# A change to a kernel

A Trainium2 kernel in raw Bass. Each change is traced through the code before it is run; then its result is given, and at the end why.

## The inputs

From the reference program:

~~~python
D_MODEL = 1024
BATCH = 1
SEQ = 512
DEPTH = 4
CHUNK = 64
N_META = 16
N_MIXERS = 3
N_POOL_LAYERS = (DEPTH + 2) // 3
N_DIFF_LAYERS = (DEPTH + 1) // 3
N_CONV_LAYERS = DEPTH // 3
POOL_WINDOWS = (2, 4, 8, 16)
POOL_GROUP = D_MODEL // len(POOL_WINDOWS)
DA_HEADS = 8
DA_HEAD_DIM = D_MODEL // (2 * DA_HEADS)
Q_BLOCK = 128
REL_BUCKETS = 32
REL_MAX_DIST = 128
CONV_WIDTH = 31
FFN_HIDDEN = ((8 * D_MODEL + 3 * 256 - 1) // (3 * 256)) * 256
RMS_EPS = 1e-6
LN_EPS = 1e-5
SUBLN_EPS = 1e-5
kernel_name = 'hybrid_pool_diffattn_conformer_trunk'
_drawn_inputs = setup_inputs
def setup_inputs(seed: int = 0) -> dict:
    key = jax.random.key(seed)
    ks = jax.random.split(key, 32)
    D, F = D_MODEL, FFN_HIDDEN
    return {
        'x': _normal(ks[0], (BATCH, SEQ, D), 1.0),
        'meta_tokens': _normal(ks[1], (N_META, D), 1.0),
        'norm_mix_g': 1.0 + _normal(ks[2], (DEPTH, D), 0.05),
        'norm_ffn_g': 1.0 + _normal(ks[3], (DEPTH, D), 0.05),
        'final_norm_g': 1.0 + _normal(ks[4], (D,), 0.05),
        'rel_bias_table': _normal(ks[5], (REL_BUCKETS, DA_HEADS), 0.5),
        'pool_w': _normal(ks[6], (N_POOL_LAYERS, len(POOL_WINDOWS), POOL_GROUP, POOL_GROUP), POOL_GROUP ** -0.5),
        'pool_b': _normal(ks[7], (N_POOL_LAYERS, D), 0.02),
        'pool_scale': 0.5 + _normal(ks[8], (N_POOL_LAYERS, D), 0.05),
        'attn_w_qkv': _normal(ks[9], (N_DIFF_LAYERS, D, 3 * D), D ** -0.5),
        'attn_w_o': _normal(ks[10], (N_DIFF_LAYERS, D, D), D ** -0.5),
        'attn_lambda_q1': _normal(ks[11], (N_DIFF_LAYERS, DA_HEAD_DIM), 0.1),
        'attn_lambda_k1': _normal(ks[12], (N_DIFF_LAYERS, DA_HEAD_DIM), 0.1),
        'attn_lambda_q2': _normal(ks[13], (N_DIFF_LAYERS, DA_HEAD_DIM), 0.1),
        'attn_lambda_k2': _normal(ks[14], (N_DIFF_LAYERS, DA_HEAD_DIM), 0.1),
        'attn_subln_g': 1.0 + _normal(ks[15], (N_DIFF_LAYERS, 2 * DA_HEAD_DIM), 0.05),
        'conv_w_in': _normal(ks[16], (N_CONV_LAYERS, D, 2 * D), D ** -0.5),
        'conv_b_in': _normal(ks[17], (N_CONV_LAYERS, 2 * D), 0.02),
        'conv_dw_w': _normal(ks[18], (N_CONV_LAYERS, CONV_WIDTH, D), CONV_WIDTH ** -0.5),
        'conv_dw_b': _normal(ks[19], (N_CONV_LAYERS, D), 0.02),
        'conv_ln_g': 1.0 + _normal(ks[20], (N_CONV_LAYERS, D), 0.05),
        'conv_ln_b': _normal(ks[21], (N_CONV_LAYERS, D), 0.02),
        'conv_w_out': _normal(ks[22], (N_CONV_LAYERS, D, D), D ** -0.5),
        'conv_b_out': _normal(ks[23], (N_CONV_LAYERS, D), 0.02),
        'ffn_w_gate': _normal(ks[24], (DEPTH, D, F), D ** -0.5),
        'ffn_w_up': _normal(ks[25], (DEPTH, D, F), D ** -0.5),
        'ffn_w_down': _normal(ks[26], (DEPTH, F, D), F ** -0.5),
    }
def setup_inputs(seed=0):
    import zlib
    import numpy as np
    out = dict(_drawn_inputs(seed))
    spreads = {}
    factors = {'conv_b_in': 6.062, 'conv_dw_b': 3.624, 'conv_ln_b': 6.416, 'conv_b_out': 4.35}
    for name, (base, spread) in spreads.items():
        noise = np.random.default_rng([zlib.crc32(name.encode()), seed]).standard_normal(out[name].shape)
        drawn = base * np.exp(spread * noise) if base else spread * noise
        out[name] = __import__('jax').numpy.asarray(drawn.astype(out[name].dtype))
    for name, factor in factors.items():
        out[name] = (out[name] * factor).astype(out[name].dtype)
    return out
~~~

## The kernel

This version passes the check below. Parts that the changes do not touch are left out, as marked.

~~~python
import math
from contextlib import ExitStack
import numpy as np
import concourse.bass as bass
from concourse import mybir
F32 = mybir.dt.float32
F32R = mybir.dt.float32r
I32 = mybir.dt.int32
ALU = mybir.AluOpType
ACT = mybir.ActivationFunctionType
ds = bass.ds
P = 128
D = 1024
SEQ = 512
META = 16
TOK = META + SEQ
HALF = TOK // 2
NB = D // P
# ... lines 19 to 25 left out
TAPS = 31
TENSOR_TAPS = 13
UPAD = TAPS - 1
WINDOWS = (2, 4, 8, 16)
EDGE = max(WINDOWS)
# ... lines 31 to 38 stand in the diff
FIRST0 = BAND0 + CUT - OVER + WIDE
LOW0 = FIRST0 + CUT
BANDS = LOW0 + EDGE
QT = SEQ // P
RMS_EPS, LN_EPS, SUBLN_EPS = 1e-6, 1e-5, 1e-5
LAM_INIT = 0.8 - 0.6 * math.exp(-0.3 * 1)
SLOT = 1024
# ... lines 46 to 52 left out
SUB = SLOT // 2
# ... lines 54 to 62 left out
(ROW_MIX, ROW_FFN, ROW_POOL_B, ROW_POOL_S, ROW_CONV_IN, ROW_DW, ROW_DWB, ROW_LNG, ROW_LNB,
 ROW_CONV_OUT, ROW_SUBLN) = 0, 4, 8, 10, 12, 14, 45, 46, 47, 48, 49
ROWS = 50
# ... lines 66 to 117 left out
class Memory:
    def __init__(self, nc, ctx):
# ... lines 120 to 122 left out
        ctx.enter_context(nc.sbuf_tensor("arena", [P, words], F32))
# ... lines 124 to 131 left out
        self.ident = new("ident", [P, P])
# ... lines 133 to 141 left out
        self.lam_s = new("lam_s", [P, 8])
        self.neg_lam = self.lam_s[:, 4:5]
        self.sub_gain = self.lam_s[:, 5:6]
# ... lines 145 to 152 left out
        self.lam_rows = new("lam_rows", [P, 4, HEAD_DIM])
        self.lam_prod = new("lam_prod", [P, HEAD_DIM])
        self.table = new("table", [HEADS, BUCKETS])
        self.rel = new("rel", [HEADS, REL_PITCH])
        self.vec_rows = new("vec_rows", [ROWS, D])
        self.x_rows = new("x_rows", [P, TILES, D])
# ... lines 159 to 233 left out
        new = Placer(nc, y_at, end)
        self.out_rows = new("out_rows", [P, QT, D])
# ... lines 236 to 242 stand in the diff
        self.rel_once_out = sem("rel_once_out")
        self.rel_out = sem("rel_out")
# ... lines 245 to 247 left out
        self.vec_zeroed = sem("vec_zeroed")
        self.vec_ready = sem("vec_ready")
# ... lines 250 to 255 stand in the diff
        self.lo_ready = sem("lo_ready")
        self.tile_used = sem("tile_used")
        self.h_ready = sem("h_ready")
# ... lines 259 to 292 left out
        self.turned = sem("turned")
# ... lines 294 to 339 left out
def wait(eng, sem, value):
    if not (isinstance(value, int) and value <= 0):
        eng.wait_ge(sem, value)
# ... lines 343 to 363 left out
def trunk(nc, a, out):
    cols, first = plan()
    tiles = len(cols)
    ctx = ExitStack()
# ... lines 368 to 373 stand in the diff
        bands_dram = nc.dram_tensor("bands_scratch", [P, 4, BANDS], F32, kind="Internal").ap()
        rel_dram = nc.dram_tensor("rel_scratch", [HEADS, P, REL_PITCH], F32, kind="Internal").ap()
        def vec_col(row, block):
            return m.vec[:, ds(block * ROWS + row, 1)]
        def blk(t, d, t0=0, n=TOK):
            return t[:, ds(d * TOK + t0, n)]
# ... lines 380 to 386 left out
        def raw_of(kind, c0, c1):
            at = 2 * SLOT * (kind == "up")
            return raw_flat[:, at + c0 * SUB:at + c1 * SUB]
        def x_blocks(low, hw):
            t = m.x_low if low else m.x_high
# ... lines 392 to 401 left out
            return 16 * (first[f"part{layer}"] // 4 + 1 + min(q // 2, MID_PARTS) + pair_of(layer, q) + 1)
        def matrix_of(layer, q, kind):
            return 2 * pair_of(layer, q) + (kind == "up")
# ... lines 405 to 415 stand in the diff
                              (ROW_LNB, "conv_ln_b"), (ROW_CONV_OUT, "conv_b_out")):
                n = a[name].shape[0]
# ... lines 418 to 424 stand in the diff
                sp.dma_start(m.w_raw[:, slot, at_col:at_col + width].rearrange("p (k c) -> p k c", k=src.shape[1]),
                             src).then_inc(raw_in[slot], 16)
            def free(off, i, per):
                if off >= SLOTS:
                    sp.wait_ge(s.lo_ready, off + i * per - SLOTS + 1)
# ... lines 430 to 435 left out
            def load_pairs(name, w0, w1, n):
                t0 = first[name]
                with sp.Fori(0, n // 2) as i:
# ... lines 439 to 441 left out
            def load_out(name, w, split, per_round):
                t0 = first[name]
                per = per_round * len(split)
                with sp.Fori(0, NB // per_round) as i:
# ... lines 446 to 450 left out
            def load_ffn(layer):
                wg, wu, wd = (a[name][layer] for name in ("ffn_w_gate", "ffn_w_up", "ffn_w_down"))
                part0, down0 = first[f"part{layer}"], first[f"down{layer}"]
                def load_product_pair(i, q):
                    f0 = HEAD_F + 2 * q
                    for slot, (w, f) in enumerate(((wg, f0 + 1), (wg, f0), (wu, f0 + 1), (wu, f0))):
                        if q in (0, 2 * MID_PARTS):
                            sp.wait_ge(s.lo_ready, i * 4 + (part0 + 2 * q + slot + 1))
                        else:
                            sp.wait_ge(s.op_lo, i * 12 + 3 * (2 * pair_of(layer, q) - 1 + slot // 2))
                        load(slot, 0, 4, columns(w, 0, D, i * (4 * P) + f * P), 0, SLOT)
                def load_part(i, j):
                    for c in range(4):
                        if j == 0:
                            free(part0 + c, 0, 4)
                        else:
                            sp.wait_ge(s.op_lo, i * 12 + 3 * (2 * pair_of(layer, 2 * j) - 1 + c // 2))
# ... lines 468 to 471 left out
                with sp.Fori(0, MID_PARTS) as i:
# ... lines 473 to 477 left out
                for d in range(NB):
                    if d < 4:
                        sp.wait_ge(s.op_lo, 3 * (2 * pair_of(layer, FFN_PAIRS) - 1 + d // 2))
# ... lines 481 to 483 left out
            load_pool("pool0", 0)
            for n, name in enumerate(("attn_lambda_q1", "attn_lambda_k1", "attn_lambda_q2", "attn_lambda_k2")):
                sp.dma_start(m.lam_rows[:, n, :], a[name].to_broadcast([P, HEAD_DIM])).then_inc(s.lam_in, 16)
            with nc.allow_non_contiguous_dma(reason="256 values, once"):
                sp.dma_start(m.table[:, :], a["rel_bias_table"].rearrange("b h -> h b")).then_inc(s.table_in, 16)
# ... lines 489 to 491 left out
            with sp.Fori(0, HEADS) as i:
# ... lines 493 to 503 left out
            sp.wait_ge(s.tile_used, tiles)
            sp.dma_start(m.gain_rows[:, :], a["final_norm_g"].rearrange("(o n) -> o n", o=1).to_broadcast([P, D]))\
                .then_inc(s.gain_in, 16)
            for i in range(QT):
                sp.wait_ge(s.out_ready, i + 1)
                sp.dma_start(out[0, i * P:(i + 1) * P, :], m.out_rows[:, i, :]).then_inc(s.out_done, 16)
            sp.wait_ge(s.out_done, 16 * QT)
        @block.gpsimd
        def _(pool):
            pool.memset(m.vec_rows[:, :], 0.0).then_inc(s.vec_zeroed, 1)
# ... lines 514 to 545 left out
            def sum_squares(r, hn):
                wait(pool, s.token_sums, r)
                wait(pool, s.rstd_sums, spreads(r))
                if r not in SUMS_OF_SQUARES:
                    pool.wait_ge(s.h_ready, NB * hn + 1)
                pool.memset(m.sumsq[:, :], 0.0)
                pool.drain()
                with pool.Fori(0, NB) as d:
# ... lines 554 to 556 left out
                    else:
                        pool.wait_ge(s.h_ready, d + (NB * hn + 1))
# ... lines 559 to 561 left out
                    pool.tensor_tensor(m.sumsq[:, :], m.sumsq[:, :], square, ALU.add).then_inc(s.sumsq_ready, 1)
# ... lines 563 to 609 left out
            with pool.Fori(0, NB - 1) as d:
                pool.wait_ge(s.cv_ready, d + 1)
                pool.tensor_tensor(m.cv_sum[:, :], m.cv_sum[:, :], blk(m.cv, d), ALU.add).then_inc(s.cv_summed, 1)
# ... lines 613 to 621 left out
        def _(pe):
# ... lines 623 to 631 left out
            def sum_tokens(r, starts=(0, 128, 256, 384, TOK - P), bank=7):
                pe.wait_ge(s.sumsq_ready, NB * (pool_sums(r) + 1))
                for n, t in enumerate(starts):
# ... lines 635 to 640 left out
            def sum_squares(r, square, between=None):
                nth = SUMS_OF_PAIRS.index(r)
                for j in range(PAIRS):
# ... lines 644 to 646 left out
                    for n, t in enumerate((0, 128, 256, 384, TOK - P)):
                        mm = pe.matmul(ps[:, 7, n * PAIRS + j:n * PAIRS + j + 1], blk(square, 2 * j, t, P),
# ... lines 649 to 656 left out
            def pool_layer(name, which, r, yn, hn):
                t0 = first[name]
                def rows_times_weights(i):
                    base = 2 * (i % 4)
                    rows = TILE_ROWS[i]
                    if i == 3 and r not in SUMS_OF_ROWS:
                        pe.wait_ge(s.rstd_ready, r + 1)
                    if i == 4:
                        pe.wait_ge(s.z_ready, TILES * which + 1)
                    for g in range(4):
# ... lines 667 to 670 left out
                        for k in range(2):
                            at = (2 * g + k) * TOK + TILE_STARTS[i]
                            for n, (y, w) in enumerate(((m.y_hi, m.w_hi), (m.y_lo, m.w_hi), (m.y_hi, m.w_lo))):
                                mm = pe.matmul(out, y[:, at:at + rows], w[:, (t0 + g) % SLOTS, k * 256:(k + 1) * 256],
                                               start=k == 0 and n == 0, stop=k == 1 and n == 2)
                        if i == TILES - 1:
                            mm.then_inc(s.tile_used, 1)
                    if i < TILES - 1:
                        mm.then_inc(s.z_done, 1)
                pe.wait_ge(s.h_ready, NB * hn)
                if r in SUMS_OF_ROWS:
                    for i in range(TILES):
                        rows_times_weights(i)
                    pe.wait_ge(s.band_ready, 1)
                else:
                    rows_times_weights(0)
                    rows_times_weights(1)
                    sum_tokens(r, TILE_STARTS)
                    for i in range(2, TILES):
                        rows_times_weights(i)
                    pe.wait_ge(s.bands_in, 16)
            def windows(d, which, hn):
                g, base = d // 2, 4 + 2 * (d % 2)
                low, high = ps[:, base, CUT:512], ps[:, base + 1, 0:WIDE]
                def z_of(i):
                    if d == 0 and i in (0, TILES - 1):
                        pe.wait_ge(s.z_ready, TILES * which + max(i + 1, TILES - 1))
                    return [t[0:TILE_ROWS[i], i, d * P:(d + 1) * P] for t in (m.z_hi, m.z_lo)]
                if d >= 2:
                    pe.wait_ge(s.h_ready, NB * hn + d - 1)
                hi, lo = z_of(0)
# ... lines 702 to 708 stand in the diff
                        mm = pe.matmul(out[:, c0:c1], z, m.bands[0:TILE_ROWS[i], g, at:at + c1 - c0],
                                       start=i == 2 and n == 0, stop=i in (1, 4) and n == 1)
                mm.then_inc(s.pooled, 1)
            def convolve(c, par):
                pe.wait_ge(s.taps_ready, c + 1)
                pe.wait_ge(s.u_lo_ready, c + 1)
                for tap in range(TENSOR_TAPS):
                    for n, (w, u) in enumerate(((m.tap_hi, m.u_hi), (m.tap_hi, m.u_lo), (m.tap_lo, m.u_hi))):
# ... lines 717 to 721 left out
            def pair_layer(name, n, e0, r, yn, hn, t0, half, conv=False, pooled=None):
                tile0 = first[name]
                def head_by_blocks():
                    if pooled is None:
                        pe.wait_ge(s.h_ready, NB * hn + 4)
# ... lines 727 to 740 left out
                def pairs(i, head, pars=range(2)):
                    for par in pars:
# ... lines 743 to 745 left out
                        elif head:
                            pe.wait_ge(s.h_ready, NB * hn + 7 + par)
                        else:
                            pe.wait_ge(s.pairs_read, i * 2 + (e0 + par - 1))
                        for c in range(2):
# ... lines 751 to 764 left out
                            if head and par == 0:
                                if c == 0:
                                    pe.wait_ge(s.h_ready, NB * (hn + 1))
# ... lines 768 to 781 left out
            def out_layer(name, hn, x_hi, x_lo, split, per_round, ready, ready0, entry, t0=0, half=HALF):
                tile0 = first[name]
                per = per_round * len(split)
                def round_of(i, head):
                    for g in range(per_round):
# ... lines 787 to 789 left out
                        else:
                            pe.wait_ge(s.h_ready, i * per_round + (NB * hn + g - 1))
# ... lines 792 to 805 left out
            def conv_out():
# ... lines 807 to 819 left out
                for g in range(NB):
                    if g >= 4:
                        pe.wait_ge(s.lo_ready, tile0 + g + 1)
                        pe.wait_ge(s.h_ready, NB * H_CONV + g - 3)
                    for k in range(NB - 2 if g < 4 else 0, NB):
                        part(g, k)
            def ffn(layer, r, yn, hn, t0=0, half=HALF, pooled=None):
# ... lines 827 to 832 left out
                def products(i, q, kind):
# ... lines 834 to 837 left out
                    def product(sub, t, bank):
                        for k in range(4):
                            at = sub * SUB + k * P
# ... lines 841 to 899 left out
                def down():
# ... lines 901 to 916 left out
                    for d in range(2, NB):
                        pe.wait_ge(s.lo_ready, down0 + d + 1)
                        if d >= 4:
                            pe.wait_ge(s.h_ready, NB * (hn + 1) + d - 3)
# ... lines 921 to 933 left out
            def project(h, par, c, k0, k1):
                head = isinstance(h, int) and h == 0
                tile0 = first["attn"]
                if k0 == 0:
                    if head and c == 0:
                        pe.wait_ge(s.h_ready, NB * H_FFN0 + 7)
# ... lines 940 to 954 left out
            def score(h, par, j):
                wait(pe, s.scores_read, h * 5 + j)
# ... lines 957 to 987 left out
            def o_sums(h):
# ... lines 989 to 992 left out
                mm.then_inc(s.turned, 1)
            def spread_factors(h):
                pe.wait_ge(s.o_diagonal, h + 1)
                pe.matmul(ps[:, 7, 0:QT * P], m.ones[:, :], m.o_diag[:, 0:QT * P], start=True, stop=True)
                pe.matmul(ps[:, 6, 0:META], m.ones[0:META, :], m.o_diag[0:META, QT * P:TOK], start=True, stop=True)\
                    .then_inc(s.turned, 1)
            def turn_rows(rows, meta):
                for i, tile in enumerate(rows):
                    pe.transpose(ps[:, 7, i * P:(i + 1) * P], tile, m.ident[:, :])
                pe.transpose(ps[:, 6, 0:P], meta, m.ident[:, :]).then_inc(s.turned, 1)
            def banks67_free(h, what):
                wait(pe, s.turned_lo, turn_number(h, what))
            def attn_out(g, k):
                tile = first["attn_out"] + g
                if k == 0:
# ... lines 1008 to 1016 left out
                    elif g >= 4:
                        pe.wait_ge(s.h_ready, NB * H_ATTN + g - 3)
# ... lines 1019 to 1023 left out
            def turn_last_weights(h):
# ... lines 1025 to 1027 left out
                pe.transpose(ps[:, 6, P:2 * P], m.weights_meta[:, :], m.ident[:, :]).then_inc(s.turned, 1)
            def attention_step(h, par, proj, mid, old):
# ... lines 1030 to 1044 left out
                if proj and isinstance(h, int) and h == 0:
                    pe.wait_ge(s.h_ready, NB * (H_FFN0 + 1))
# ... lines 1047 to 1071 left out
                if mid:
                    banks67_free(h, "w01")
                    turn_weights(h1, (0, 1)).then_inc(s.turned, 1)
# ... lines 1075 to 1086 left out
                if mid:
                    banks67_free(h, "w2")
                    turn_weights(h1, (2,)).then_inc(s.turned, 1)
            def attention_end():
# ... lines 1091 to 1105 left out
                for g in range(3):
                    attn_out(g, HEADS - 1)
                for g in range(3, NB):
# ... lines 1109 to 1124 stand in the diff
            mm.then_inc(s.rows_turned, 1)
            pe.wait_ge(s.vec_ready, 1)
            pool_layer("pool0", 0, R_POOL0, Y_POOL0, H_POOL0)
# ... lines 1128 to 1146 left out
            for hf in range(2):
                mm = pe.matmul(ps[:, 4 + hf, 0:HALF], m.ones[:, :], blk(m.cv, NB - 1, hf * HALF, HALF),
# ... lines 1149 to 1159 left out
            pe.wait_ge(s.h_ready, NB * (H_FFN3 + 1))
            for i in range(QT):
                if i == 3:
                    pe.wait_ge(s.rstd_ready, R_FINAL + 1)
                for d in range(NB):
                    col = d * TOK + META + i * P
                    mm = pe.transpose(ps[:, 2 * i + d // 4, (d % 4) * P:(d % 4 + 1) * P], m.h[:, col:col + P],
                                      m.ident[:, :])
# ... lines 1168 to 1179 left out
        def _(act):
# ... lines 1181 to 1188 left out
            def y_hi(d, hn, yn, row, t0, n):
                act.wait_ge(s.h_ready, d + (NB * hn + 1))
                act.activation(blk(m.y_hi, d, t0, n), blk(m.h, d, t0, n), ACT.Copy, scale=vec_col(row, d))\
                   .then_inc(s.y_hi_ready, 1)
            def squares(ready, ready0, src, square):
                for d in range(NB):
                    act.wait_ge(ready, ready0 + d + 1)
                    act.activation(blk(square, d), blk(src, d), ACT.Square).then_inc(s.square_ready, 1)
# ... lines 1197 to 1211 left out
            def pool_layer(name, which, r, y_in, hn, yn, row):
# ... lines 1213 to 1215 left out
                if name == "pool0":
                    act.wait_ge(s.vec_ready, 1)
                    for d in range(NB):
                        y_hi(d, H_IN, Y_POOL0, ROW_MIX + 0, 0, TOK)
                    act.wait_ge(s.band_built, 1)
                    act.activation(m.bands[:, :, 0:LOW0], m.bands_raw[:, :, :], ACT.Copy).then_inc(s.band_hi_ready, 1)
# ... lines 1222 to 1228 stand in the diff
                if name == "pool0":
                    act.wait_ge(s.band_ready, 1)
                    act.dma_start(bands_dram, m.bands[:, :, :].bitcast(F32)).then_inc(s.bands_out, 16)
                act.wait_ge(s.tok_ready, which + 1)
                for i in range(TILES):
                    if i < TILES - 1:
                        act.wait_ge(s.z_done, (TILES - 1) * which + i + 1)
                    else:
                        act.wait_ge(s.tile_used, tile0 + 4)
# ... lines 1238 to 1243 stand in the diff
                    y_hi(d, hn, yn, row, 0, TOK)
                    act.activation(blk(m.x_square, d), blk(m.h, d), ACT.Square).then_inc(s.square_ready, 1)
                if name == "pool0":
                    act.wait_ge(s.rel_ready, 1)
                    act.dma_start(rel_once, m.rel[:, :]).then_inc(s.rel_once_out, 16)
            def ffn(layer, hn, yn, row, t0=0, n=TOK):
# ... lines 1250 to 1253 left out
                def pair(f):
# ... lines 1255 to 1261 left out
                    act.activation(blk(m.hid_hi, f, t0, n), m.hid[:, 0:n], ACT.Copy).then_inc(s.hid_hi_ready, 1)
# ... lines 1263 to 1341 left out
            def exponentials(h, j):
# ... lines 1343 to 1345 left out
                for c in range(2):
                    e = act.activation(m.scores[0:rows, c, 0:keys], m.scores[0:rows, c, 0:keys], ACT.Exp,
                                       bias=m.neg_max[0:rows, c:c + 1], accum_out=m.row_sum[0:rows, 5 * c + j:5 * c + j + 1])
                e.then_inc(s.exps_ready, 1)
            def weights_hi(h, what, j0, j1):
                act.wait_ge(s.turned, turn_number(h, what) + 1)
# ... lines 1352 to 1360 left out
            def copy_rows(h):
                act.wait_ge(s.pv_done, h + 1)
                wait(act, s.o_lo_ready, h)
                wait(act, s.o_guessed, h)
# ... lines 1365 to 1368 left out
            def o_hi(h):
                act.wait_ge(s.o_normed, h + 1)
                act.activation(blk(m.o_hi, h), m.o_raw[:, :], ACT.Copy).then_inc(s.o_hi_ready, 1)
            def attention_step(h, proj, mid, old):
# ... lines 1373 to 1386 left out
                if mid:
                    act.wait_ge(s.turned, turn_number(h, "v") + 1)
# ... lines 1389 to 1406 left out
                if proj:
                    wait(act, s.scores_done, h * 5)
                    for c, (hi, x) in enumerate(((m.q_hi, m.q), (m.k_hi, m.k))):
                        act.wait_ge(s.qkv_read, h * 3 + (c + 1))
                        act.activation(hi[:, :], x[:, :], ACT.Copy).then_inc(s.qk_hi_ready, 1)
                if mid:
                    weights_hi(h, "w2", 2, 2)
                    exponentials(h1, 4)
# ... lines 1415 to 1422 stand in the diff
            for t in range(2):
                split_hi(t, 0, 0, cols[t])
            pool_layer("pool0", 0, R_POOL0, Y_POOL0, H_POOL0, Y_FFN0, ROW_FFN + 0)
            act.wait_ge(s.lam_sums, 1)
            act.activation(m.lam_s[:, 2:4], m.lam_s[:, 0:2], ACT.Exp).then_inc(s.lam_exps, 1)
# ... lines 1428 to 1441 left out
            def conv_gate(c):
                par = conv_parity[0] % 2
                conv_parity[0] += 1
                wait(act, s.conv_done, c - 1)
                for tap in range(TENSOR_TAPS):
                    for dst, w in ((m.tap_hi, m.vec_hi), (m.tap_lo, m.vec_lo)):
                        e = act.activation(dst[:, par, tap, :], m.ident[:, :], ACT.Copy,
                                           scale=w[:, ds(c * ROWS + (ROW_DW + tap), 1)].bitcast(F32))
                e.then_inc(s.taps_ready, 1)
                act.wait_ge(s.pairs_read, c + (2 * HEAD_F + 1))
                act.activation(m.cv_sig[:, :], m.cv_gate[:, :], ACT.Sigmoid, bias=vec_col(ROW_CONV_IN + 1, c))\
# ... lines 1453 to 1463 left out
            for c in range(NB):
                act.wait_ge(s.cv_scaled, c + 1)
                act.activation(blk(m.cv, c), blk(m.cv, c), ACT.Silu, scale=vec_col(ROW_LNG, c),
                               bias=vec_col(ROW_LNB, c)).then_inc(s.cv_silu_ready, 1)
                act.wait_ge(s.cv_silu_ready, c + 1)
                act.activation(blk(m.cv_hi, c), blk(m.cv, c), ACT.Copy).then_inc(s.cv_hi_ready, 1)
            def conv_out(d):
                y_hi(d, H_CONV, Y_FFN2, ROW_FFN + 2, 0, TOK)
                act.activation(blk(m.cv_square, d), blk(m.h, d), ACT.Square).then_inc(s.square_ready, 1)
# ... lines 1473 to 1477 left out
        def _(dve):
# ... lines 1479 to 1485 left out
            def y_lo(d, yn, row, t0, n):
                dve.wait_ge(s.y_hi_ready, d + (NB * yn + 1))
                dve.scalar_tensor_tensor(out=blk(m.y_lo, d, t0, n), in0=blk(m.h, d, t0, n), scalar=vec_col(row, d),
                                         in1=blk(m.y_hi, d, t0, n).bitcast(F32), op0=ALU.mult, op1=ALU.subtract)\
# ... lines 1490 to 1504 left out
            def add_squares(r, j, square):
                dve.wait_ge(s.square_ready, squares_before(r) + 2 * j + 2)
                a, b = blk(square, 2 * j), blk(square, 2 * j + 1)
                dve.tensor_tensor(a, a, b, ALU.add).then_inc(s.square_pairs, 1)
            def rstd_of(r, eps, n=5, spread=True):
                dve.wait_ge(s.token_sums, r + 1)
                sums = m.tok_x[:, 0:n] if r in SUMS_OF_ROWS else ps[:, 7, 0:n]
                if r in SUMS_OF_PAIRS:
                    sums = m.tok_x[:, 0:n]
                    dve.tensor_reduce(out=sums, in_=ps[:, 7, 0:n * PAIRS].rearrange("p (n j) -> p n j", j=PAIRS),
                                      axis=mybir.AxisListType.X, op=ALU.add)
                    dve.drain()
                e = dve.tensor_scalar(m.tok_x[:, 0:n], sums, 1.0 / D, eps, ALU.mult, ALU.add)
# ... lines 1518 to 1523 left out
                for i in range(QT):
                    dve.tensor_scalar(m.square[:, i * P:(i + 1) * P], m.ident[:, :], m.tok_r[:, i:i + 1], None,
                                      ALU.mult)
                dve.tensor_scalar(m.square[:, QT * P:TOK], m.ident[:, P - META:P], m.tok_r[:, QT:QT + 1], None,
# ... lines 1528 to 1554 left out
            def pool_layer(name, which, r, yn, hn, row):
                tile0 = first[name]
                def add_windows(d):
# ... lines 1558 to 1560 left out
                    means = ps[:, base:base + 2, :].rearrange("p b n -> p (b n)")[:, CUT:CUT + TOK]
                    dve.scalar_tensor_tensor(out=blk(m.h, d), in0=means, scalar=vec_col(ROW_POOL_S + which, d),
                                             in1=blk(m.h, d), op0=ALU.mult, op1=ALU.add).then_inc(s.h_ready, 1)
                for c in (2, 3):
                    split_lo(tile0 + c, 0, 0, cols[tile0 + c])
                if name == "pool0":
                    for d in range(NB):
                        y_lo(d, Y_POOL0, ROW_MIX + 0, 0, TOK)
                    dve.wait_ge(s.band_hi_ready, 1)
                    dve.tensor_tensor(m.bands[:, :, LOW0:BANDS], m.bands_raw[:, :, FIRST0:FIRST0 + EDGE],
# ... lines 1571 to 1576 stand in the diff
                    two = [t[0:n, i, :].rearrange("p (b n) -> p b n", b=2) for t in (m.z_lo, m.z_hi)]
                    dve.scalar_tensor_tensor(out=two[0], in0=ps[0:n, base:base + 2, :], scalar=m.tok_r[0:n, i:i + 1],
                                             in1=two[1].bitcast(F32), op0=ALU.mult, op1=ALU.subtract)\
# ... lines 1580 to 1587 left out
            def out_rounds(name, per_group, n_rounds, half, t0, bank_bias, yn, row, sets=(0, 4), early=0):
                def add(d):
# ... lines 1590 to 1593 left out
                    hd = halves(blk(m.h, d, t0, SEQ if half == SEQ else 2 * half), half)
                    if bank_bias is None:
                        e = dve.tensor_tensor(hd, banks(base, half), hd, ALU.add)
                    else:
                        e = dve.scalar_tensor_tensor(out=hd, in0=banks(base, half), scalar=vec_col(bank_bias, d),
                                                     in1=hd, op0=ALU.add, op1=ALU.add)
                    e.then_inc(s.h_ready, 1)
                def low(d):
# ... lines 1602 to 1604 left out
                rounds(name, NB, per_group, n_rounds, low, None, early, add)
            def ffn(layer, r, yn, row, t0=0, half=HALF):
# ... lines 1607 to 1611 left out
                def scaled_rows():
                    for d in range(NB):
                        e = dve.scalar_tensor_tensor(out=blk(m.x_low if d < 4 else m.x_high, d % 4, 0, n), in0=blk(m.h, d, t0, n),
                                                     scalar=vec_col(ROW_FFN + layer, d), in1=m.rstd[:, t0:t0 + n],
                                                     op0=ALU.mult, op1=ALU.mult)
                    e.then_inc(s.x_made, 1)
                def factor_lo(nth, first_t, n_t, src):
                    dve.wait_ge(s.t_hi_ready, 4 * layer + nth)
                    at = (slice(None), slice(first_t, first_t + n_t) if n_t > 1 else first_t, slice(None), slice(0, hw))
                    dve.tensor_tensor(m.t_lo[at], src, m.t_hi[at].bitcast(F32), ALU.subtract).then_inc(s.t_ready, 1)
                def factors_first():
                    low, high = x_blocks(True, hw), x_blocks(False, hw)
                    dve.wait_ge(s.x_made, 2 * layer + 1)
                    dve.tensor_tensor(low[:, 1], low[:, 1], low[:, 0], ALU.subtract)
                    factor_lo(1, B11, 1, low[:, 0])
                    factor_lo(2, B21, 2, high)
                def factors_second():
                    low, high = x_blocks(True, hw), x_blocks(False, hw)
                    dve.drain()
                    dve.tensor_tensor(high[:, 1], high[:, 1], low[:, 1], ALU.subtract)
                    dve.drain()
                    dve.tensor_tensor(high[:, 0], high[:, 0], high[:, 1], ALU.subtract)
                    dve.tensor_tensor(low[:, 0], high[:, 1], low[:, 0], ALU.subtract).then_inc(s.x_made, 1)
# ... lines 1635 to 1657 left out
                def operands_lo(i, q, kind, step):
                    mat = matrix_of(layer, q, kind)
                    c0, c1, sub = ((1, 4, 0), (2, 4, 3), (0, 2, 5))[step - 1]
                    hi, lo = ring[kind]
                    at = slice(sub * SUB, (sub + c1 - c0) * SUB)
# ... lines 1663 to 1677 left out
                def add_c11(i, q, kind):
                    dst, at = (m.gate4, 0) if kind == "gate" else (m.up4, HALF)
# ... lines 1680 to 1683 left out
                    dve.tensor_tensor(dst[:, 0:2, 0:hw], ps[:, 2:4, 0:hw], s1, ALU.add).then_inc(s.c11_ready, 1)
                def add_c22(i, q, kind):
# ... lines 1686 to 1692 left out
                    dve.tensor_tensor(dst[:, 3, 0:hw], ps[:, 5, 0:hw], two[:, 0], ALU.add).then_inc(s.c22_ready, 1)
                def add_c21(i, q, kind):
                    dst = m.gate4 if kind == "gate" else m.up4
                    dve.wait_ge(s.products, i * 28 + PRODUCTS * (matrix_of(layer, q, kind) + 1))
                    dve.tensor_tensor(dst[:, 1:3, 0:hw], ps[:, 6:8, 0:hw], two, ALU.add).then_inc(s.c21_ready, 1)
# ... lines 1698 to 1730 left out
                def add_part(i, j, c):
# ... lines 1732 to 1738 left out
                    dve.tensor_tensor(hd, src, hd, ALU.add).then_inc(s.part_read, 1)
# ... lines 1740 to 1794 left out
            def combine(h, j):
# ... lines 1796 to 1804 left out
                dve.scalar_tensor_tensor(out=w[0:rows, 0:keys], in0=m.scores[0:rows, 1, 0:keys],
                                         scalar=m.row_ratio[0:rows, 0:1], in1=m.scores[0:rows, 0, 0:keys],
                                         op0=ALU.mult, op1=ALU.add).then_inc(s.weights_ready, 1)
                if j == QT:
                    wait(dve, s.o_guessed, h)
                    dve.scalar_tensor_tensor(out=m.row_eps[:, :], in0=m.row_sum[:, 0:5], scalar=SUBLN_EPS,
                                             in1=m.row_sum[:, 0:5], op0=ALU.mult, op1=ALU.mult)
            def weights_lo(h, what, j0, j1):
# ... lines 1813 to 1815 left out
                at = (slice(None), slice(0, keys), slice(j0 * P, (j1 + 1) * P))
# ... lines 1817 to 1824 left out
            def guess_factors(h, step):
                dve.wait_ge(s.turned, turn_number(step, "sums") + 1)
                dve.scalar_tensor_tensor(out=m.o_x[:, :], in0=ps[:, 6, 0:QT + 1], scalar=1.0 / P,
                                         in1=m.row_eps[:, :], op0=ALU.mult, op1=ALU.add).then_inc(s.turned_lo, 1)
# ... lines 1829 to 1833 left out
            def norm_rows(h, step):
                dve.wait_ge(s.turned, turn_number(step, "o") + 1)
# ... lines 1836 to 1841 left out
            def o_lo(h):
                dve.wait_ge(s.o_hi_ready, h + 1)
                dve.tensor_tensor(blk(m.o_lo, h), m.o_raw[:, :], blk(m.o_hi, h).bitcast(F32), ALU.subtract)\
                   .then_inc(s.o_lo_ready, 1)
            def read_projection(h, par, c, x, scale):
                dve.wait_ge(s.tile_used, h * 4 + (first["attn"] + (1, 2, 4)[c]))
                dve.scalar_tensor_tensor(out=halves(x[:, :]), in0=banks(proj_banks(par, c), HALF), scalar=scale,
                                         in1=halves(m.rstd[:, :]), op0=ALU.mult, op1=ALU.mult)\
                   .then_inc(s.qkv_read, 1)
            def attention_step(h, par, proj, mid, old):
# ... lines 1852 to 1898 left out
                if proj:
                    read_projection(h, par, 2, m.v, 1.0)
                    for c, (lo, hi, x) in enumerate(((m.q_lo, m.q_hi, m.q), (m.k_lo, m.k_hi, m.k))):
# ... lines 1902 to 1906 left out
                    combine(h1, 4)
                if proj:
                    split_lo(t0 + 5, h, 4, SLOT)
# ... lines 1910 to 1935 stand in the diff
                                     in1=m.lam_s[:, 2:3], op0=ALU.add, op1=ALU.subtract)
            ffn(0, R_FFN0, Y_ATTN, ROW_MIX + 1)
            attention_step(0, 0, True, False, False)
# ... lines 1939 to 1952 left out
            def add_products(c, par):
                dve.wait_ge(s.conv_done, c + 1)
                dve.tensor_tensor(halves(blk(m.cv, c)), banks(4 * par + 2, HALF), halves(blk(m.cv, c)), ALU.add)\
                   .then_inc(s.cv_ready, 1)
            def conv_block(c):
# ... lines 1958 to 1967 left out
                dve.scalar_tensor_tensor(out=m.cv_u[:, UPAD:], in0=m.cv_a[:, :], scalar=vec_col(ROW_CONV_IN, c),
                                         in1=m.cv_sig[:, :], op0=ALU.add, op1=ALU.mult).then_inc(s.u_ready, 1)
                dve.drain()
                sums = (blk(m.cv, c), m.cv_odd[:, :])
                for n, tap in enumerate(range(TENSOR_TAPS, TAPS)):
                    u = m.cv_u[:, tap:tap + TOK]
                    if n == 0:
                        dve.tensor_scalar(sums[0], u, vec_col(ROW_DW + tap, c), vec_col(ROW_DWB, c), ALU.mult, ALU.add)
                    elif n == 1:
                        dve.tensor_scalar(sums[1], u, vec_col(ROW_DW + tap, c), None, ALU.mult)
                    else:
                        if n % 2 == 0:
                            dve.drain()
                        dve.scalar_tensor_tensor(out=sums[n % 2], in0=u, scalar=vec_col(ROW_DW + tap, c),
                                                 in1=sums[n % 2], op0=ALU.mult, op1=ALU.add)
# ... lines 1983 to 1989 left out
                dve.tensor_tensor(sums[0], sums[0], sums[1], ALU.add)
# ... lines 1991 to 1999 left out
            for c in range(NB):
                dve.tensor_tensor(blk(m.cv, c), blk(m.cv, c), m.cv_mean[:, :], ALU.subtract)\
# ... lines 2002 to 2012 left out
            for c in range(NB):
                dve.tensor_tensor(blk(m.cv, c), blk(m.cv, c), m.rstd[:, :], ALU.mult).then_inc(s.cv_scaled, 1)
# ... lines 2015 to 2046 left out
~~~

## The check

Each version is built for the chip and then run in the instruction-level simulator with its race detector on. The run must end, and the outputs must be finite and agree with the reference within bounds. A version can fail by a data race, a semaphore race, a deadlock, NaN or inf, wrong values, a read of memory that it has not written, or a refusal by the build. The simulator fills memory that was never written with NaN and refuses most reads of bytes that still belong to an earlier tile.

## Change 1, to the kernel above

~~~diff
--- before.py
+++ after.py
@@ -31,8 +31,9 @@
 CUT = 2 * P
 OVER = CUT - EDGE + 1
 TILES = 5
-TILE_STARTS = (0, P, OVER, OVER + P, OVER + 2 * P)
-TILE_ROWS = (P, P, P, P, TOK - OVER - 2 * P)
+LAST = 32
+TILE_STARTS = (0, P, OVER, OVER + P, TOK - LAST)
+TILE_ROWS = (P, P, P, TOK - LAST - OVER - P, LAST)
 WIDE = TOK - CUT
 BAND0 = TILE_STARTS[-1] - CUT
 BAND_N = P + EDGE
@@ -236,7 +237,6 @@
         self.gain_rows = new("gain_rows", [P, D])
 class Semaphores:
     def __init__(self, sem):
-        self.x_in = sem("x_in")
         self.vec_in = sem("vec_in")
         self.lam_in = sem("lam_in")
         self.table_in = sem("table_in")
@@ -250,6 +250,7 @@
         self.consts_ready = sem("consts_ready")
         self.rel_ready = sem("rel_ready")
         self.rows_turned = sem("rows_turned")
+        self.turned_read = sem("turned_read")
         self.lam_sums = sem("lam_sums")
         self.lam_exps = sem("lam_exps")
         self.hi_ready = sem("hi_ready")
@@ -368,6 +369,7 @@
     with ctx:
         m = Memory(nc, ctx)
         s = Semaphores(lambda name: ctx.enter_context(nc.semaphore(name)))
+        x_in = [ctx.enter_context(nc.semaphore(f"x_in{i}")) for i in range(TILES)]
         raw_in = [ctx.enter_context(nc.semaphore(f"raw_in{i}")) for i in range(SLOTS)]
         ps = ctx.enter_context(nc.psum_tensor("ps", [P, 8, 512], F32))
         rel_once = nc.dram_tensor("rel_once", [HEADS, REL_PITCH], F32, kind="Internal").ap()
@@ -405,11 +407,11 @@
         block = ctx.enter_context(nc.Block())
         @block.sync
         def _(sp):
-            sp.dma_start(m.x_rows[0:META, 0, :], a["meta_tokens"]).then_inc(s.x_in, 16)
-            sp.dma_start(m.x_rows[META:P, 0, :], a["x"][0, 0:P - META, :]).then_inc(s.x_in, 16)
+            sp.dma_start(m.x_rows[0:META, 0, :], a["meta_tokens"]).then_inc(x_in[0], 16)
+            sp.dma_start(m.x_rows[META:P, 0, :], a["x"][0, 0:P - META, :]).then_inc(x_in[0], 16)
             for i in range(1, TILES):
-                t, n = TILE_STARTS[i] - META, TILE_ROWS[i]
-                sp.dma_start(m.x_rows[0:n, i, :], a["x"][0, t:t + n, :]).then_inc(s.x_in, 16)
+                t, n = TILE_STARTS[i] - META, LAST if i == TILES - 1 else P
+                sp.dma_start(m.x_rows[0:n, i, :], a["x"][0, t:t + n, :]).then_inc(x_in[i], 16)
             sp.wait_ge(s.vec_zeroed, 1)
             for row, name in ((ROW_MIX, "norm_mix_g"), (ROW_FFN, "norm_ffn_g"), (ROW_POOL_B, "pool_b"),
                               (ROW_POOL_S, "pool_scale"), (ROW_DWB, "conv_dw_b"), (ROW_LNG, "conv_ln_g"),
@@ -418,7 +420,8 @@
                 sp.dma_start(m.vec_rows[row:row + n, :], a[name]).then_inc(s.vec_in, 16)
             sp.dma_start(m.vec_rows[ROW_CONV_IN:ROW_CONV_IN + 2, :],
                          a["conv_b_in"].rearrange("o (r n) -> (o r) n", r=2)).then_inc(s.vec_in, 16)
-            sp.dma_start(m.vec_rows[ROW_DW:ROW_DW + TAPS, :], a["conv_dw_w"][0]).then_inc(s.vec_in, 16)
+            for t, n in ((0, 16), (16, TAPS - 16)):
+                sp.dma_start(m.vec_rows[ROW_DW + t:ROW_DW + t + n, :], a["conv_dw_w"][0, t:t + n, :]).then_inc(s.vec_in, 16)
             sp.dma_start(m.vec_rows[ROW_SUBLN:ROW_SUBLN + 1, 0:P], a["attn_subln_g"]).then_inc(s.vec_in, 16)
             def load(off, i, per, src, at_col, width):
                 slot = off % SLOTS
@@ -702,7 +705,7 @@
                 pe.matmul(low, hi, m.bands[:, g, FIRST0:FIRST0 + CUT], start=True, stop=False)
                 pe.matmul(low, lo, m.bands[:, g, FIRST0:FIRST0 + CUT], start=False, stop=False)
                 pe.matmul(low[:, 0:EDGE], hi, m.bands[:, g, LOW0:BANDS], start=False, stop=False)
-                for i, out, c0, c1 in ((1, low, 0, CUT), (2, high, 0, WIDE), (3, high, 0, WIDE), (4, high, 0, WIDE)):
+                for i, out, c0, c1 in ((1, low, P, CUT), (2, high, 0, WIDE), (3, high, OVER + P - CUT - 1, CUT), (4, high, WIDE - LAST, WIDE)):
                     hi, lo = z_of(i)
                     at = BAND0 + c0 + (CUT if i > 1 else 0) - TILE_STARTS[i]
                     for n, z in enumerate((hi, lo)):
@@ -1109,16 +1112,15 @@
                     for k in range(HEADS):
                         attn_out(g, k)
             pe.wait_ge(s.consts_ready, 1)
-            pe.wait_ge(s.x_in, 16 * (TILES + 1))
-            for d in range(NB):
-                wait(pe, s.h_ready, d - 2)
-                for i, t in enumerate(TILE_STARTS):
-                    n = OVER - P if i == 1 else TILE_ROWS[i]
-                    at = 512 - OVER + t if t < OVER else t - OVER
-                    mm = pe.transpose(ps[:, 2 * (d % 3) + (t >= OVER), at:at + n], m.x_rows[0:n, i, d * P:(d + 1) * P],
-                                      m.ident[0:n, 0:n])
+            for i, n in enumerate(TILE_ROWS):
+                pe.wait_ge(x_in[i], 32 if i == 0 else 16)
+                if i >= 3:
+                    pe.wait_ge(s.turned_read, i - 2)
+                for d in range(NB):
+                    mm = pe.transpose(ps[:, 2 * (i % 3) + d // 4, (d % 4) * P:(d % 4) * P + n],
+                                      m.x_rows[0:n, i, d * P:(d + 1) * P], m.ident[0:n, 0:n])
                 mm.then_inc(s.rows_turned, 1)
-            pe.wait_ge(s.vec_in, 16 * 11)
+            pe.wait_ge(s.vec_in, 16 * 12)
             for d in range(NB):
                 mm = pe.transpose(ps[:, 7, d * ROWS:(d + 1) * ROWS], m.vec_rows[:, d * P:(d + 1) * P],
                                   m.ident[0:ROWS, 0:ROWS])
@@ -1222,7 +1224,7 @@
                 else:
                     act.wait_ge(s.token_sums, r + 1)
                 act.wait_ge(s.vec_bias_ready, 1)
-                for d in range(NB):
+                def add_bias(d):
                     act.wait_ge(s.y_ready, NB * y_in + d + 1)
                     act.activation(blk(m.h, d), blk(m.h, d), ACT.Identity, bias=m.pool_bs[:, which, d:d + 1])\
                        .then_inc(s.h_biased, 1)
@@ -1238,6 +1240,9 @@
                     base, n = 2 * (i % 4), TILE_ROWS[i]
                     act.activation(m.z_hi[0:n, i, :].rearrange("p (b n) -> p b n", b=2), ps[0:n, base:base + 2, :],
                                    ACT.Copy, scale=m.tok_r[0:n, i:i + 1]).then_inc(s.z_hi_ready, 1)
+                    if i < TILES - 1:
+                        add_bias(2 * i)
+                        add_bias(2 * i + 1)
                 for c in (4, 5):
                     split_hi(tile0 + c, 0, 0, cols[tile0 + c])
                 for d in range(NB):
@@ -1415,8 +1420,8 @@
                 if old and not mid:
                     o_hi(h2)
             act.wait_ge(s.tok_cleared, 1)
-            act.wait_ge(s.x_in, 16 * (TILES + 1))
             for i, n in enumerate(TILE_ROWS):
+                act.wait_ge(x_in[i], 32 if i == 0 else 16)
                 e = act.activation(m.row_squares[0:n, i, :], m.x_rows[0:n, i, :], ACT.Square,
                                    accum_out=m.tok_x[0:n, i:i + 1])
             e.then_inc(s.token_sums, 1)
@@ -1571,6 +1576,15 @@
                                       m.bands[:, :, FIRST0:FIRST0 + EDGE].bitcast(F32), ALU.subtract)\
                        .then_inc(s.band_ready, 1)
                 rstd_of(r, RMS_EPS, TILES, False)
+                if name == "pool0":
+                    dve.wait_ge(s.lam_in, 16 * 4)
+                    for n in range(2):
+                        dve.drain()
+                        e = dve.tensor_tensor_reduce(out=m.lam_prod[:, :], in0=m.lam_rows[:, 2 * n, :],
+                                                     in1=m.lam_rows[:, 2 * n + 1, :], scale=1.0, scalar=0.0, op0=ALU.mult,
+                                                     op1=ALU.add, accum_out=m.lam_s[:, n:n + 1])
+                    e.then_inc(s.lam_sums, 1)
+                    dve.tensor_scalar(m.sub_gain[:, :], vec_col(ROW_SUBLN, 0), 1.0 - LAM_INIT, None, ALU.mult)
                 for i in range(TILES):
                     base, n = 2 * (i % 4), TILE_ROWS[i]
                     dve.wait_ge(s.z_hi_ready, TILES * which + i + 1)
@@ -1910,26 +1924,23 @@
                 if old and not mid:
                     norm_rows(h2, h)
                     o_lo(h2)
-            for d in range(NB):
-                dve.wait_ge(s.rows_turned, d + 1)
-                turned = ps[:, 2 * (d % 3):2 * (d % 3) + 2, :].rearrange("p b n -> p (b n)")[:, 512 - OVER:512 - OVER + TOK]
-                dve.tensor_copy(blk(m.h, d), turned).then_inc(s.h_ready, 1)
+            for i, n in enumerate(TILE_ROWS):
+                dve.wait_ge(s.rows_turned, i + 1)
+                at = TILE_STARTS[i]
+                for b in range(2):
+                    e = dve.tensor_copy(m.h[:, 4 * b * TOK:4 * (b + 1) * TOK].rearrange("p (d t) -> p d t", d=4)[:, :, at:at + n],
+                                        ps[:, 2 * (i % 3) + b, :].rearrange("p (d t) -> p d t", d=4)[:, :, 0:n])
+                if i < TILES - 1:
+                    e.then_inc(s.turned_read, 1)
+            e.then_inc(s.h_ready, NB)
             for t in range(2):
                 split_lo(t, 0, 0, cols[t])
-            dve.wait_ge(s.rows_turned, NB + 1)
+            dve.wait_ge(s.rows_turned, TILES + 1)
             dve.tensor_copy(m.vec[:, :], ps[:, 7, 0:NB * ROWS]).then_inc(s.vec_ready, 1)
             dve.drain()
             by_block = m.vec[:, :].rearrange("p (d r) -> p r d", d=NB)
             dve.tensor_tensor(m.pool_bs[:, :, :], by_block[:, ROW_POOL_B:ROW_POOL_B + 2, :],
                               by_block[:, ROW_POOL_S:ROW_POOL_S + 2, :], ALU.mult).then_inc(s.vec_bias_ready, 1)
-            dve.wait_ge(s.lam_in, 16 * 4)
-            for n in range(2):
-                dve.drain()
-                e = dve.tensor_tensor_reduce(out=m.lam_prod[:, :], in0=m.lam_rows[:, 2 * n, :],
-                                             in1=m.lam_rows[:, 2 * n + 1, :], scale=1.0, scalar=0.0, op0=ALU.mult,
-                                             op1=ALU.add, accum_out=m.lam_s[:, n:n + 1])
-            e.then_inc(s.lam_sums, 1)
-            dve.tensor_scalar(m.sub_gain[:, :], vec_col(ROW_SUBLN, 0), 1.0 - LAM_INIT, None, ALU.mult)
             pool_layer("pool0", 0, R_POOL0, Y_FFN0, H_POOL0, ROW_FFN + 0)
             dve.wait_ge(s.lam_exps, 1)
             dve.scalar_tensor_tensor(out=m.neg_lam[:, :], in0=m.lam_s[:, 3:4], scalar=-LAM_INIT,
~~~

### Trace

1. The hunks in order:
 - Tile constants: `LAST`, `TILE_STARTS`, `TILE_ROWS`, and through them BAND0, FIRST0, LOW0, BANDS.
 - `s.x_in` becomes the list `x_in[0..4]`; `s.turned_read` is new.
 - SP loads `x_rows` with a new row count, and splits the conv_dw_w load in two.
 - `windows` narrows three column ranges.
 - PE transposes x by tile into banks 0-5; the vec_in target is 16*12.
 - ACT `add_bias` moves into the z loop; ACT waits per tile.
 - DVE's lambda block moves into `pool_layer`; DVE copies PSUM to h by tile, and `h_ready` gets one increment of NB.

2. Constants. OVER = 256-16+1 = 241, TOK = 528, WIDE = 272. Starts are (0,128,241,369,496) and rows (128,128,128,127,32). Tile 3 covers 369..495 and tile 4 covers 496..527. BAND0 = 240, FIRST0 = 240+256-241+272 = 527, LOW0 = 783, BANDS = 799, one less than before each. Storage shrinks. The builder of `bands_raw` is left out; its printed users all go through these names.

3. Do the narrowed products still cover every band entry? A row k feeds outputs t with k <= t-start <= k+15.
 - i=1: columns 128..256, at = 240+128-128 = 240. Outputs 128..255 are all that tile 1 can touch in `low`.
 - i=2: at = 240+256-241 = 255, ending at 527 = FIRST0, so it does not run into the first-block columns. It starts the whole `high` range.
 - i=3: c0 = 241+128-256-1 = 112, c1 = 256, at = 240+112+256-369 = 239. Outputs 368..511; tile 3 touches 369..510. Covered.
 - i=4: c0 = 240, c1 = 272, at = 240+240+256-496 = 240. Outputs 496..527, exactly.
 - Output 256 needs rows 241..256, all in tile 2, and `low` ends at 255. No row is counted twice in either half.

4. Written bits in these groups. `low` starts with tile 0 over 256 columns, `high` with tile 2 over 272, so later narrower matmuls add where bits are set. The stop flag now lands on a sub-range; the Trainium skill's PSUM page says `last_mm` behaves as 0. On the chip, by that page, it clears and ends nothing.

5. Loads. Tile 1 takes x rows 112..239, tile 2 225..352, tile 3 353..480 (128 rows, of which 127 are used), tile 4 480..511. None exceeds 512. `x_in[0]` gets 32 from two DMAs and both readers wait 32; the others get and wait 16. This separates completions that once shared a counter.

6. vec_in: eight loads in the list, CONV_IN, two for DW, SUBLN: 12, and PE waits 16*12. DW rows are 14..29 and 30..44, all 31 taps.

7. PE against DVE on PSUM. Tile 0 uses banks 0,1; tile 1 banks 2,3; tile 2 banks 4,5; tile 3 banks 0,1 after `turned_read` >= 1; tile 4 banks 2,3 after >= 2. DVE increments after the b=1 copy of tiles 0..3. Tile 3's writes therefore follow tile 0's reads, and the DVE copy then in flight is on banks 2,3 or 4,5. `rows_turned` reaches 1..5, then 6 for the vectors, matching `TILES + 1`. Columns read are 0..n-1 of each 128-column block, exactly those the transposes wrote. The next PE user of banks 0-5 waits `h_ready` NB, after the last copy; bank 7 waits `vec_ready`.

8. h layout. Half b covers d = 4b..4b+3, destination columns d*528+at..+n, matching `blk`. Union: 0..127, 128..255, 241..368, 369..495, 496..527, which is all 528. Columns 241..255 are written twice, by tile 1 and tile 2, with the same token values. Both writers are DVE; can the undrained write-after-write be a race? The same half's two writes have one other copy between them. The skill's PSUM page describes the queue as strict FIFO, and its Vector page a next op that does not start until the pipe empties; the Vector page's warning is about a read after a write. No read of h comes before the final increment. The order holds by that page, yet the lambda loop keeps a drain between two writes of `lam_prod`, so this stays the change's weak spot.

9. `e.then_inc(s.h_ready, NB)`: one jump from 0 to 8. ACT's `y_hi(d, H_IN, ...)` wait for d+1 is met by that single increment, with all h complete. Later counts on NB multiples are unchanged. The skill lists compute increments as 1, against which an increment of 8 is unusual; nothing printed shows a refusal.

10. `add_bias`. After z_hi(0..3) come d = 0,1; 2,3; 4,5; 6,7: all eight, before z_hi(4). Its y_ready wait needs y parts that PE already needed for z_done, so no cycle. The `tok_ready` wait now precedes it, and in pool3 the `token_sums` wait still does. PE's windows need `z_ready` for tile 4, behind z_hi(4), so biases are in front of the last windows; `add_windows`' own wait is left out, but d=0 already uses all five tiles.

11. Lambda block. It needs `lam_in` 64 from SP; DVE waited for it earlier before, so the later wait adds no cycle. ACT waits `lam_sums` only after its pool layer, and DVE waits `lam_exps` after that. `vec` was written and drained. ACT may now write z while `lam_rows` is read; whether those buffers overlap is in left-out placement lines. `rel`, placed near them, is still read after the z loop.

12. Row counts elsewhere. Tile 3 writes 127 PSUM partitions and z reads 0:127; tile 4 uses 0:32. ACT squares the same rows, after its wait on `tok_cleared`. `sum_tokens` with start 496 has its clipping in left-out lines; start 497 also passed the end at 128 rows, so clipping must exist there.

13. Weighing: band arithmetic, bank reuse and counts close. The riskiest new access is the doubled write of h columns 241..255, closed by DVE's in-order queue and the final `h_ready` increment; the late lambda reads come next. The forecast is a pass.

Verdict before the run: it passes the check (chance of passing: 73 in 100).

### Result

The version failed with a data race.

~~~text
RaceCondition: Single-core race (core 0)
WRITE(h_49) without proper synchronization with prior op WRITE(h_49) which is DVE instruction #3, but this WRITE is only synchronized with DVE instructions through #0.
Prior Instruction I-14992 : DVE TensorCopy wait:S[rows_turned]>=2 out=[dt.float32@h_49_set+128:[[4224, 128], [528, 4], [1, 128]]] in=[dt.float32@ps_set+1024:[[4096, 128], [1, 512]]] 
Current Instruction I-14995 : DVE TensorCopy wait:S[rows_turned]>=3 out=[dt.float32@h_49_set+241:[[4224, 128], [528, 4], [1, 128]]] in=[dt.float32@ps_set+2048:[[4096, 128], [1, 512]]] 
~~~

## Trying a fix

The message names two DVE copies into h. I-14992 waits `rows_turned` >= 2 and writes 128 columns from 128 in each of four blocks (tile 1); I-14995 waits for 3 and writes 128 columns from 241 (tile 2). Both cover 241..255. The new loop copies `n` columns at `TILE_STARTS[i]`, and DVE has neither a wait on its own completion nor a drain between these copies; `rows_turned` comes from PE, whose tile 2 transposes waited for no DVE copy. The check wants more than queue order here. The removed transposes cut tile 1 to `OVER - P` = 113 columns; the new copy lost that cut. A repair must order the writes or make them disjoint. Restoring the cut on the copy makes them disjoint and leaves the row tiles needed by z whole. The other neighbours meet without overlap.

~~~diff
--- before.py
+++ after.py
@@ -1928,4 +1928,5 @@
                 dve.wait_ge(s.rows_turned, i + 1)
                 at = TILE_STARTS[i]
+                n = OVER - P if i == 1 else n
                 for b in range(2):
                     e = dve.tensor_copy(m.h[:, 4 * b * TOK:4 * (b + 1) * TOK].rearrange("p (d t) -> p d t", d=4)[:, :, at:at + n],
~~~

The copies now write 0..127, 128..240, 241..368, 369..495 and 496..527 in every block: 528 columns, each once, with 241..255 supplied by tile 2. No count or storage size changes, and unread PSUM columns of tile 1 are harmless. The remaining risk is a fault hidden by this early stop, such as late lambda reads against an unseen placement, or left-out users of the new row counts. The arithmetic favours a pass. Chance of passing: 83 in 100.

The patched version passed the check.

The run confirms that a copy of 113 columns for tile 1 is enough for the check; the patched version was not run on a chip. The patch cures the fault: no column of `h` is written twice, and no order is added. It gives up neither an overlap of work nor a part of the change. The printed tile copies show no further place to mend. The other hunks passed only together, so no run proves one alone.

## Why change 1 failed

The rule that decides is the message's: two overlapping writes on DVE need synchronization, and program order is not enough. The wait on `rows_turned` cannot supply it, because `if i >= 3` guards `turned_read` on PE. Before the change each DVE `tensor_copy` wrote one `blk(m.h, d)`, so these outputs were disjoint.

On a chip this overlap would be harmless by the code. Rows 113..127 of tile 1 and rows 0..14 of tile 2 hold the same tokens, both are transposed and copied as fp32, and `h` is read only after the last copy's increment. Either order of landing leaves the same values. That was not run.

The trace in hindsight. Step 8 found the exact overlap, "Columns 241..255 are written twice", and closed it with "The order holds by that page". It took queue order for an ordering of writes. The Trainium skill's Vector page adds that a next op that is not held starts earlier. These copies start in the same partition quadrant in PSUM and in SBUF, so its model of held instructions does not hold the second one, and the order claimed does not follow from it.

The printed code showed the convention: the lambda loop has `dve.drain()` between two writes of `lam_prod`, and `conv_block` drains between updates of the same sum. No drain stands between the tile copies. Step 8 saw the first of these and still went on. The removed line `n = OVER - P if i == 1 else TILE_ROWS[i]` showed as well that tile 1 had been cut short at tile 2's start. The equal values that step 8 noted bear on the result, not on the check for unordered accesses.

Step 13 repeated the false closure by naming DVE's in-order queue. The late lambda reads it ranked next stand in the patched version too, so they caused no failure in this check.

To carry over. When a copy is regrouped from disjoint blocks into tiles that overlap, compute each output range and look for a drain or a semaphore wait between any two that share bytes, even on one engine and with equal values. For this check, Vector queue order does not order the two writes.
